# A change to a kernel

A Trainium2 kernel in Tile. Each change is traced through the code before it is run; then its result is given, and at the end why.

## The reference

~~~python
import jax, jax.numpy as jnp
from jax import lax
import numpy as np
D_MODEL = 1024
BATCH = 1
SEQ = 512
DEPTH = 2
DEC_BATCH = 8
DEC_SEQ = 4
PAST_LEN = 4096
PAGE_SIZE = 128
N_MIXERS = 2
N_CONV_LAYERS = (DEPTH + 1) // 2
N_RET_LAYERS = DEPTH // 2
CONV_WIDTH = 3
N_HEADS = 4
QK_DIM = D_MODEL
HEAD_DK = QK_DIM // N_HEADS
V_DIM = 2 * D_MODEL
HEAD_DV = V_DIM // N_HEADS
RET_IN = 2 * QK_DIM + 2 * V_DIM
CHUNK = 128
D_FF = -(-8 * D_MODEL // (3 * 256)) * 256
RMS_EPS = 1e-6
GN_EPS = 1e-6
ROPE_BASE = 10000.0
kernel_name = "hybrid_shortconv_retention_decode_step"
def rmsnorm(x, g):
    xf = x.astype(jnp.float32)
    y = xf * lax.rsqrt(jnp.mean(xf * xf, axis=-1, keepdims=True) + RMS_EPS)
    return (y * g.astype(jnp.float32)).astype(x.dtype)
def swiglu(x, w_gate, w_up, w_down):
    return (jax.nn.silu(x @ w_gate) * (x @ w_up)) @ w_down
def short_conv_mixer(x, buf, w_in, w_conv, w_out):
    L = x.shape[1]
    b, c, h = jnp.split(x @ w_in, 3, axis=-1)
    u = c * h
    full = jnp.concatenate([buf.astype(u.dtype), u], axis=1)
    y = sum(w_conv[j] * full[:, j:j + L] for j in range(CONV_WIDTH))
    out = (b * y) @ w_out
    return out, full[:, -(CONV_WIDTH - 1):]
def rotary(x, pos):
    half = x.shape[-1] // 2
    inv = ROPE_BASE ** (-jnp.arange(half, dtype=jnp.float32) / half)
    ang = pos.astype(jnp.float32)[:, None] * inv[None, :]
    cos, sin = jnp.cos(ang), jnp.sin(ang)
    xf = x.astype(jnp.float32)
    x1, x2 = xf[..., :half], xf[..., half:]
    return jnp.concatenate([x1 * cos - x2 * sin, x1 * sin + x2 * cos], axis=-1).astype(x.dtype)
def retention_chunkwise(q, k, v, s0):
    B, H, L, _ = q.shape
    C = L if L <= CHUNK else CHUNK
    n = L // C
    dt = q.dtype
    log_g = jnp.log(1.0 - 2.0 ** (-5.0 - jnp.arange(H, dtype=jnp.float32)))
    idx = jnp.arange(C, dtype=jnp.float32)
    diff = idx[:, None] - idx[None, :]
    decay = jnp.where(diff[None] >= 0, jnp.exp(jnp.maximum(diff, 0.0)[None] * log_g[:, None, None]), 0.0).astype(dt)
    cross_w = jnp.exp((idx[None] + 1.0) * log_g[:, None]).astype(dt)
    state_w = jnp.exp((C - 1.0 - idx[None]) * log_g[:, None]).astype(dt)
    chunk_decay = jnp.exp(C * log_g).astype(dt)
    def to_chunks(t):
        return jnp.moveaxis(t.reshape(B, H, n, C, t.shape[-1]), 2, 0)
    def step(S, qkv):
        qc, kc, vc = qkv
        scores = jnp.einsum('bhid,bhjd->bhij', qc, kc) * decay
        inner = jnp.einsum('bhij,bhjv->bhiv', scores, vc)
        cross = jnp.einsum('bhid,bhdv->bhiv', qc, S) * cross_w[:, :, None]
        S_new = S * chunk_decay[:, None, None] + jnp.einsum('bhjd,bhjv->bhdv', kc * state_w[:, :, None], vc)
        return S_new, inner + cross
    S, o = lax.scan(step, s0.astype(dt), (to_chunks(q), to_chunks(k), to_chunks(v)))
    o = jnp.moveaxis(o, 0, 2).reshape(B, H, L, v.shape[-1])
    return o, S
def retention_mixer(x, s0, pos, w_in, gn_g, w_out):
    B, L, _ = x.shape
    z = x @ w_in
    q, k, v, g = jnp.split(z, [QK_DIM, 2 * QK_DIM, 2 * QK_DIM + V_DIM], axis=-1)
    q = q.reshape(B, L, N_HEADS, HEAD_DK).transpose(0, 2, 1, 3)
    k = k.reshape(B, L, N_HEADS, HEAD_DK).transpose(0, 2, 1, 3)
    v = v.reshape(B, L, N_HEADS, HEAD_DV).transpose(0, 2, 1, 3)
    q = rotary(q, pos)
    k = rotary(k, pos) * (HEAD_DK ** -0.5)
    o, S = retention_chunkwise(q, k, v, s0)
    of = o.astype(jnp.float32)
    mu = jnp.mean(of, axis=-1, keepdims=True)
    var = jnp.mean(jnp.square(of - mu), axis=-1, keepdims=True)
    of = (of - mu) * lax.rsqrt(var + GN_EPS)
    of = of.transpose(0, 2, 1, 3).reshape(B, L, V_DIM) * gn_g.astype(jnp.float32)
    out = (jax.nn.silu(g) * of.astype(x.dtype)) @ w_out
    return out, S
def trunk(x, conv_bufs, ret_states, pos, norm_mix, norm_ffn, conv_w_in, conv_w, conv_w_out,
          ret_w_in, ret_gn, ret_w_out, ffn_w_gate, ffn_w_up, ffn_w_down, final_norm):
    new_conv, new_ret = [], []
    for i in range(DEPTH):
        j = i // N_MIXERS
        h = rmsnorm(x, norm_mix[i])
        if i % N_MIXERS == 0:
            m, st = short_conv_mixer(h, conv_bufs[j], conv_w_in[j], conv_w[j], conv_w_out[j])
            new_conv.append(st)
        else:
            m, st = retention_mixer(h, ret_states[j], pos, ret_w_in[j], ret_gn[j], ret_w_out[j])
            new_ret.append(st)
        x = x + m
        x = x + swiglu(rmsnorm(x, norm_ffn[i]), ffn_w_gate[i], ffn_w_up[i], ffn_w_down[i])
    return rmsnorm(x, final_norm), jnp.stack(new_conv), jnp.stack(new_ret)
def setup_inputs(seed: int = 0) -> dict:
    key = jax.random.key(seed)
    ks = jax.random.split(key, 16)
    nrm = jax.random.normal
    D = D_MODEL
    return {
        "x_prompt": nrm(ks[0], (BATCH, SEQ, D), jnp.float32),
        "x_sample": nrm(ks[1], (DEC_BATCH, DEC_SEQ, D), jnp.float32),
        "state_conv": nrm(ks[2], (N_CONV_LAYERS, DEC_BATCH, CONV_WIDTH - 1, D), jnp.float32),
        "state_ret": 0.5 * nrm(ks[3], (N_RET_LAYERS, DEC_BATCH, N_HEADS, HEAD_DK, HEAD_DV), jnp.float32),
        "norm_mix": 1.0 + 0.02 * nrm(ks[4], (DEPTH, D), jnp.float32),
        "norm_ffn": 1.0 + 0.02 * nrm(ks[5], (DEPTH, D), jnp.float32),
        "conv_w_in": nrm(ks[6], (N_CONV_LAYERS, D, 3 * D), jnp.float32) * D ** -0.5,
        "conv_w": nrm(ks[7], (N_CONV_LAYERS, CONV_WIDTH, D), jnp.float32) * CONV_WIDTH ** -0.5,
        "conv_w_out": nrm(ks[8], (N_CONV_LAYERS, D, D), jnp.float32) * D ** -0.5,
        "ret_w_in": nrm(ks[9], (N_RET_LAYERS, D, RET_IN), jnp.float32) * D ** -0.5,
        "ret_gn": 1.0 + 0.02 * nrm(ks[10], (N_RET_LAYERS, V_DIM), jnp.float32),
        "ret_w_out": nrm(ks[11], (N_RET_LAYERS, V_DIM, D), jnp.float32) * V_DIM ** -0.5,
        "ffn_w_gate": nrm(ks[12], (DEPTH, D, D_FF), jnp.float32) * D ** -0.5,
        "ffn_w_up": nrm(ks[13], (DEPTH, D, D_FF), jnp.float32) * D ** -0.5,
        "ffn_w_down": nrm(ks[14], (DEPTH, D_FF, D), jnp.float32) * D_FF ** -0.5,
        "final_norm": 1.0 + 0.02 * nrm(ks[15], (D,), jnp.float32),
    }
def reference(x_prompt, x_sample, state_conv, state_ret, norm_mix, norm_ffn, conv_w_in, conv_w,
              conv_w_out, ret_w_in, ret_gn, ret_w_out, ffn_w_gate, ffn_w_up, ffn_w_down, final_norm):
    Bp, Lp, _ = x_prompt.shape
    Ls = x_sample.shape[1]
    conv0 = jnp.zeros((N_CONV_LAYERS, Bp, CONV_WIDTH - 1, D_MODEL), x_prompt.dtype)
    ret0 = jnp.zeros((N_RET_LAYERS, Bp, N_HEADS, HEAD_DK, HEAD_DV), x_prompt.dtype)
    pos_p = jnp.arange(Lp, dtype=jnp.float32)
    pos_s = PAST_LEN + jnp.arange(Ls, dtype=jnp.float32)
    w = (norm_mix, norm_ffn, conv_w_in, conv_w, conv_w_out, ret_w_in, ret_gn, ret_w_out,
         ffn_w_gate, ffn_w_up, ffn_w_down, final_norm)
    y_prompt, conv_prompt, ret_prompt = trunk(x_prompt, conv0, ret0, pos_p, *w)
    y_sample, conv_sample, ret_sample = trunk(x_sample, state_conv, state_ret, pos_s, *w)
    return (y_prompt, y_sample, conv_prompt, conv_sample, ret_prompt, ret_sample)
_drawn_inputs = setup_inputs
def setup_inputs(seed=0):
    import zlib
    import numpy as np
    out = dict(_drawn_inputs(seed))
    spreads = {}
    factors = {'norm_ffn': 3.157, 'ret_gn': 7.439, 'final_norm': 2.848}
    for name, (base, spread) in spreads.items():
        noise = np.random.default_rng([zlib.crc32(name.encode()), seed]).standard_normal(out[name].shape)
        drawn = base * np.exp(spread * noise) if base else spread * noise
        out[name] = __import__('jax').numpy.asarray(drawn.astype(out[name].dtype))
    for name, factor in factors.items():
        out[name] = (out[name] * factor).astype(out[name].dtype)
    return out
~~~

## The kernel

This version passes the check below. Parts that the changes do not touch are left out, as marked.

~~~python
from contextlib import ExitStack
import concourse.bass as bass
import concourse.tile as tile
from concourse import mybir
from concourse._compat import with_exitstack
F32 = mybir.dt.float32
F32R = mybir.dt.float32r
AF = mybir.ActivationFunctionType
ALU = mybir.AluOpType
P = 128
D = 1024
KT = D // P
SEQ = 512
NB = 8
DS = 4
NS = NB * DS
NSLOT = NB * (2 + DS)
T = SEQ + NS
TS = NSLOT + SEQ
HT = T // 2
NH = 4
DV = 512
# ... lines 23 to 25 left out
KP = KT // 2
GROUP = 3
PAST = 4096
EPS = 1e-6
# ... lines 30 to 35 left out
MADE = [0, 4, 2, 6, 3, 7, 1, 5]
# ... lines 37 to 41 left out
def hybrid_decode_kernel(ctx: ExitStack, tc: tile.TileContext, a: dict, o: dict):
    nc = tc.nc
    const = ctx.enter_context(tc.tile_pool(name="const", bufs=1))
    resid = ctx.enter_context(tc.tile_pool(name="resid", bufs=1))
    wts = ctx.enter_context(tc.tile_pool(name="wts", bufs=3))
    uid = [0]
    def nm(s):
        uid[0] += 1
        return f"{s}_{uid[0]}"
    ps = ctx.enter_context(tc.tile_pool(name="ps", bufs=2, space=bass.MemoryType.PSUM))
    kinds, at = ["m"], [0]
    def wide(kind):
        kinds[0], at[0] = kind, 0
    def psum():
        kind = kinds[0][at[0] % len(kinds[0])]
        at[0] += 1
# ... lines 58 to 62 left out
    def half(pt, hf):
        return pt[hf] if isinstance(pt, list) else pt[:, hf, :]
    def each(fn, pt, *aps):
        if isinstance(pt, list):
            for hf in range(2):
                fn(pt[hf][:, :HT], *[ap[:, hf, :] for ap in aps])
# ... lines 69 to 73 left out
    mask_s, ident, mean_w = rest[:, :NS], rest[:, NS : NS + P], rest[:, NS + P :]
    mask_r = cb[:, 1312:]
    columns = [(mask_p, slice(0, 512)), (where_p, slice(800, 1312)), (mask_r, slice(1312, NCONST)), (rest, slice(512, 800))]
# ... lines 77 to 82 left out
    def g_mix(layer, kt):
        return vec[:, layer * KT + kt : layer * KT + kt + 1]
    def g_ffn(layer, kt):
        return vec[:, 16 + layer * KT + kt : 16 + layer * KT + kt + 1]
# ... lines 87 to 92 left out
    x = [resid.tile([P, T], F32, tag=f"x{k}", name=f"x{k}") for k in range(KT)]
    parts = resid.tile([P, 2 * KT, T], F32R, tag="parts", name="parts")
    xh, xl = [[parts[:, i * KT + k, :] for k in range(KT)] for i in range(2)]
    blocks_of_parts = parts.rearrange("p a (b c) -> p (a b) c", b=2)
    sqacc = resid.tile([P, T], F32, tag="sqacc", name="sqacc")
    sqlast = resid.tile([P, T], F32, tag="sqlast", name="sqlast")
    R = resid.tile([P, 2, HT], F32, tag="R", name="R")
    rN = resid.tile([P, 6], F32, tag="rN", name="rN")
# ... lines 101 to 103 left out
    def parts2(n, pool=None, tags=("wh", "wl")):
        return [(pool or wts).tile([P, n], F32R, tag=t, name=nm(t)) for t in tags]
    def load_piece(src, n, parts=False, sw=None, keep=None, adding=False):
        if sw is None:
            w = wts.tile([P, n], F32, tag="w", name=nm("w"))
            wh, wl = parts2(n)
        else:
            w = sw.tile([P, n], F32, tag="w2", name=nm("w2"))
            wh, wl = parts2(n, sw, ("h2", "l2"))
        def load(c=slice(0, n), queue=nc.sync):
            last_load[0] = queue.dma_start(w[:, c], src[:, c])
        def parted(c=slice(0, n)):
            if adding:
                return (split_adding if adding is True else mixed)(wh, wl, w, src)
            return split(wh[:, c], wl[:, c], w[:, c])
        if keep is not None:
            keep.append(w)
        if parts:
            return wh, wl, load, parted
        load()
        parted()
        return wh, wl
    last_product = [None]
    def mm3(out, lh, ll, rh, rl, start, stop):
        nc.tensor.matmul(out, lh, rh, start=start, stop=False, skip_group_check=True)
        nc.tensor.matmul(out, lh, rl, start=False, stop=False, skip_group_check=True)
        last_product[0] = nc.tensor.matmul(out, ll, rh, start=False, stop=stop, skip_group_check=True)
    def project(pt, wh, wl, off, ah, al, first=True, last=True, ks=None, hfs=(0, 1), weave=iter(())):
        ks = list(ks or range(len(ah)))
        for k in ks:
            c = slice(off + k * P, off + (k + 1) * P)
            for i, (w, act) in enumerate(((wh, ah), (wh, al), (wl, ah))):
                for hf in hfs:
                    last_product[0] = nc.tensor.matmul(
                        half(pt, hf)[:, :HT],
                        w[:, c],
                        act[k][:, hf * HT : (hf + 1) * HT],
                        start=(first and k == ks[0] and i == 0),
                        stop=(last and k == ks[-1] and i == 2),
                    )
            next(weave, None)
    last_low, last_minus, last_mixed = [None], [None], [None]
    def halves(t):
        return t.rearrange("p (a b) -> p a b", a=2)
    def split(dh, dl, src):
        h = nc.scalar.activation(dh, src, AF.Copy)
        last_low[0] = nc.vector.tensor_sub(dl, src, dh.bitcast(F32))
        return h
    def split_adding(dh, dl, w, src=None):
        src = w if src is None else src
        nc.scalar.activation(dh, w, AF.Copy)
        last_minus[0] = nc.scalar.activation(dl, dh.bitcast(F32), AF.Copy, scale=-1.0)
        nc.gpsimd.dma_start(like(dl, src), src, accum_op=ALU.add)
    def like(t, src):
        return t.rearrange("p (s c) -> p s c", s=2) if len(src.shape) > len(t.shape) else t
    last_x = [None, None]
    def split_x(kt, gain, c=slice(0, T)):
        h = last_x[0] = nc.scalar.activation(xh[kt][:, c], x[kt][:, c], AF.Copy, scale=gain)
        last_x[1] = nc.vector.scalar_tensor_tensor(
            xl[kt][:, c], x[kt][:, c], gain, xh[kt][:, c].bitcast(F32), op0=ALU.mult, op1=ALU.subtract
# ... lines 164 to 175 stand in the diff
            (add or nc.gpsimd).tensor_tensor(sqacc[:, c], sqacc[:, c], sq[:, c], op=ALU.add)
    def rsqrt(out, var, n, eps=None):
        if eps is None:
            nc.vector.tensor_scalar_add(out, var, EPS)
        else:
            nc.vector.tensor_add(out, var, eps)
        nc.gpsimd.tensor_tensor(out, out, expo[: out.shape[0], :n], op=ALU.pow)
    def spread(out, tt, lo, hi):
        return nc.tensor.matmul(
            out, rN[:, tt : tt + 1].to_broadcast([P, P]), ident[:, lo:hi], start=True, stop=True, skip_group_check=True
        )
    def rms_scale(sample=False, pt=None, rest=4):
        n = 6 if sample else 5
        pt = pt or psum()
        ms = half(pt, 0)[:, 496:502]
        cols = [slice(tt * P, (tt + 1) * P) for tt in range(4)] + [slice(T - P, T), slice(SEQ, T)]
        for tt in range(n):
            lhs = sqacc[:, cols[tt]]
            if tt == 5:
                lhs = sqlast[:, :P]
                nc.vector.tensor_copy(
                    lhs.rearrange("p (g c) -> p g c", c=NS),
                    sqacc[:, SEQ:].unsqueeze(1).to_broadcast([P, P // NS, NS]),
                )
            nc.tensor.matmul(ms[:, tt : tt + 1], lhs, mean_w[:, 0:1], start=True, stop=True)
            if tt < n - 1:
                yield
        rsqrt(rN[:, :n], ms[:, :n], n)
        for _ in range(rest):
            yield
        for tt, hf, at, lo, hi in (
            (0, 0, 0, 0, P), (1, 0, P, 0, P), (2, 0, 2 * P, 0, HT - 2 * P),
            (2, 1, 0, HT - 2 * P, P), (3, 1, 3 * P - HT, 0, P), (4, 1, SEQ - HT, P - NS, P),
        ):
            spread(half(pt, hf)[:, at : at + hi - lo], tt, lo, hi)
        each(lambda p, r: nc.scalar.activation(r, p, AF.Copy), pt, R)
    def drain(steps):
        for _ in steps:
            pass
    last_residual = [None]
    def residual(kt, pt):
        def add(p, xk):
            last_residual[0] = nc.vector.tensor_add(xk, xk, p)
        each(add, pt, halves(x[kt]))
# ... lines 220 to 228 left out
    def mixed(wh, wl, w, src):
        n = w.shape[1] // 2
        nc.scalar.activation(wh, w, AF.Copy)
        last_mixed[0] = nc.vector.tensor_sub(wl[:, :n], w[:, :n], wh[:, :n].bitcast(F32))
        nc.scalar.activation(wl[:, n:], wh[:, n:].bitcast(F32), AF.Copy, scale=-1.0)
        nc.gpsimd.dma_start(wl[:, n:], src[:, 1, :] if len(src.shape) == 3 else src[:, n:], accum_op=ALU.add)
    def weights7(src1, src2, sw, n, adding=False, spare=None, first=1, fourth=False, whole=False):
        order = (first, 1 - first)
        two = {i: wts.tile([P, 2 * n], F32, tag="w", name=nm("w")) for i in order[: 1 if fourth else 2]}
        two.setdefault(order[1], free[:, : 2 * n])
# ... lines 239 to 241 left out
        for i in order:
# ... lines 243 to 250 left out
        behind, p1, p2 = last_minus[0], parts2(2 * n), parts2(2 * n, sw, ("h2", "l2"))
# ... lines 252 to 255 left out
        with tc.issue_after(behind.ins) if adding else ExitStack():
# ... lines 257 to 260 left out
        with tc.issue_after(behind.ins) if adding else ExitStack():
            split(*p4, w4)
        def part(p, at):
            return [t[:, at * n : (at + 1) * n] for t in p]
# ... lines 265 to 269 left out
    class Job:
        def __init__(self, srcs, operand, sw, take, third=None, ks=range(KP), **places):
            self.srcs, self.operand, self.sw, self.take = srcs, operand, sw, take
            self.third, self.places, self.ks = third or bank, places, list(ks)
        order = (6, 5, 2)
        weave = iter(())
        def prepare(self, adding=False):
            self.w = weights7(*self.srcs, self.sw, len(self.ks) * P, adding, **self.places)
        def product(self, out, which, first):
            wh, wl = self.w[which]
            for j, k in enumerate(self.ks):
                c = slice(j * P, (j + 1) * P)
                bh, bl = self.operand(k, which)
                for i, (w, b) in enumerate(((wh, bh), (wh, bl), (wl, bh))):
                    last = nc.tensor.matmul(
                        out, w[:, c], b,
                        start=(first and j == 0 and i == 0), stop=(j == len(self.ks) - 1 and i == 2),
                        skip_group_check=True,
                    )
                if which not in (5, 6, 2):
                    with tc.issue_after(last.ins):
                        next(self.weave, None)
        def begin(self):
            self.a = bank()[:, :HT]
            self.product(self.a, 1, True)
            self.take("u1", self.a)
        def middle(self):
            for which in self.order:
                if which == 6:
                    self.product(self.a, 6, False)
                    self.take("u2", self.a)
                elif which == 5:
                    self.c = self.third()[:, :HT]
                    self.product(self.c, 5, True)
                    self.take("p5", self.c)
                else:
                    self.b = bank()[:, :HT]
                    self.product(self.b, 2, True)
                    self.take("c11", self.b)
            self.product(self.a, 7, False)
            self.take("u3", self.a)
        def end(self):
            self.product(self.c, 3, False)
# ... lines 313 to 326 stand in the diff
            job.end()
            after(i)
    def summed(dst, finish):
        def take(what, src):
            d = dst()
            first = {"u1": d[:, 0, :HT], "u2": d[:, 0, HT:], "p5": d[:, 1, HT:]}
            more = {"c11": first["u1"], "c12": first["u2"], "u3": first["p5"]}
            if what in first:
                nc.scalar.activation(first[what], src, AF.Copy)
            elif what in more:
                nc.vector.tensor_add(more[what], more[what], src)
            finish(what, src)
        return take
    wide("mmss")
    with ExitStack() as c0:
        low = c0.enter_context(tc.tile_pool(name="cv0", bufs=1, reuse_waits="tile"))
        sw = c0.enter_context(tc.tile_pool(name="cvs", bufs=1, reuse_waits="tile"))
        tp = c0.enter_context(tc.tile_pool(name="cv", bufs=4, reuse_waits="tile"))
        one = c0.enter_context(tc.tile_pool(name="cv1", bufs=1, reuse_waits="tile"))
        high = c0.enter_context(tc.tile_pool(name="cv2", bufs=1, side="right", reuse_waits="tile"))
        R2 = halves(sqlast)
        st = mask_p[:, : KT * NB * 2].rearrange("p (k b s) -> p k b s", k=KT, b=NB)
        cs = mask_p[:, P : P + KT * 18].rearrange("p (k n) -> p k n", k=KT)
        sum_place = where_p
        u = one.tile([P, 2, 2 + TS], F32, tag="u", name="u")
# ... lines 352 to 358 stand in the diff
            pieces[1][2](parts[0], nc.scalar)
            queued = last_load[0]
            pieces[2][2](parts[0])
            with tc.issue_after(queued.ins):
                nc.scalar.activation(R[:, 0, 0:1], ones[:, 0:1], AF.Silu)
            wm = bank()
            for _ in range(WARM):
                nc.tensor.matmul(wm[:, :P], ones, ones, start=True, stop=True)
            steps = [lambda c=slice(hf * HT, (hf + 1) * HT): split_x(0, g_mix(0, 0), c) for hf in range(2)]
            steps[1:1] = [lambda: pieces[0][3](parts[0])]
            steps += [lambda p=p: p[3](parts[0]) for p in pieces[1:]]
# ... lines 370 to 379 stand in the diff
                    last = step()
            nc.sync.dma_start(rest, a["cb"][:, columns[3][1]])
            nc.sync.dma_start(st, a["st"])
            with tc.issue_after(last.ins):
                for kt in range(KT):
                    square_sum(kt, None, add=nc.vector)
            pts = [psum() for _ in range(3)]
            for kt in range(KT):
                for p, pt in zip(pieces, pts):
                    project(pt, p[0], p[1], 0, xh, xl, kt == 0, kt == KT - 1, ks=[kt])
            return pts
        def products(f, js, weave=iter(())):
            pts = []
            for j in js:
                wh, wl = load_piece(a["cvin"][3 * f + j], KT * P)
                pt = psum()
                project(pt, wh, wl, 0, xh, xl, weave=weave)
                pts.append(pt)
            return pts
        sums = {}
        def operand_sums(k):
            f = fs[k]
            for j in range(2):
                kt = k + j * KP
# ... lines 404 to 409 left out
            sums[k] = [one.tile([P, 4, HT], F32R, tag=f"{t}{k}", name=nm(t)) for t in ("oh", "ol")]
            split(*sums[k], f)
        def operand(k, which):
            if which in (1, 2, 3):
                kt, c = k + (KP if which > 1 else 0), slice(HT, T) if which == 3 else slice(0, HT)
                return xh[kt][:, c], xl[kt][:, c]
            return [t[:, {5: 0, 7: 1, 4: 2, 6: 3}[which], :] for t in sums[k]]
        def temp(tag, n=T):
            return tp.tile([P, 2 * TS], F32, tag="t", name=nm(tag))[:, : 2 * n].rearrange("p (a b) -> p a b", a=2)
# ... lines 419 to 424 left out
        def taps(f, scaled=True):
            y = temp("y", TS)
            for i in range(2):
                nc.scalar.activation(y[:, i, :], u[:, i, :TS], AF.Copy, scale=w_cv(0, f + i))
                for j in (1, 2):
                    nc.vector.scalar_tensor_tensor(
                        y[:, i, :], u[:, i, j : j + TS], w_cv(j, f + i), y[:, i, :], op0=ALU.mult, op1=ALU.add
# ... lines 432 to 436 left out
            if scaled:
                r = R.rearrange("p a b -> p (a b)").unsqueeze(1).to_broadcast([P, 2, T])
# ... lines 439 to 441 left out
        def mixed_in(b, y, f):
            nc.vector.tensor_mul(b[:, :, :SEQ], b[:, :, :SEQ], y[:, :, NSLOT:])
            nc.vector.tensor_mul(tokens(b), tokens(b), slots(y)[..., :DS])
            yhh = low.tile([P, 2, T], F32R, tag=f"y{f // 2}", name=nm("yh"))
# ... lines 446 to 448 left out
        yll = high.tile([P, KT, T], F32R, tag="yl", name="yl")
# ... lines 450 to 452 left out
        steps = rms_scale(rest=5)
        pts = [start()]
        for d, pt in zip((b, c), pts[0]):
            each(lambda p, di: nc.scalar.activation(di, p, AF.Copy), pt, halves(d[:, 0, :]))
        pts.append(products(1, range(3), steps))
# ... lines 458 to 462 left out
        for i in range(2):
            ph = pts[i][2]
            nc.vector.tensor_mul(u[:, i, NSLOT + 2 : NSLOT + 2 + HT], half(ph, 0)[:, :HT], c[:, i, :HT])
            nc.vector.tensor_mul(u[:, i, NSLOT + 2 + HT :], half(ph, 1)[:, : SEQ - HT], c[:, i, HT:SEQ])
            nc.vector.tensor_mul(
                slots(u)[:, i, :, 2:], half(ph, 1)[:, SEQ - HT : HT].rearrange("p (b s) -> p b s", s=DS),
# ... lines 469 to 474 left out
        def job(f, j):
            def take(what, src):
# ... lines 477 to 479 left out
                if j == 1:
                    r = sqlast.unsqueeze(1).to_broadcast([P, 2, T])
# ... lines 482 to 501 left out
        jobs = [job(f, j) for f in range(2, KT, 2) for j in (1, 2, 0) if f > 2 or j != 1]
        wide("m")
        jobs[0].prepare()
        with ExitStack() as order:
            for last in (last_x[0], last_x[1], last_square[0]):
                order.enter_context(tc.issue_after(last.ins))
            for k in range(KP):
                operand_sums(k)
        mixed_in(b, taps(0, False), 0)
        run(jobs, (2, 5, 6), lambda i: None, iter(()))
# ... lines 512 to 514 left out
        for n in PAIRED[0][:2]:
            early.append((*load_piece(a["cvout"][n], KT * P), psum()))
            project(early[-1][2], *early[-1][:2], 0, yh, yl, last=False, ks=range(KT - 2))
        for i, n in enumerate(PAIRED[0]):
            if i < 2:
                wh, wl, pt = early[i]
                project(pt, wh, wl, 0, yh, yl, first=False, ks=(KT - 2, KT - 1))
            else:
                wh, wl = load_piece(a["cvout"][n], KT * P)
                pt = psum()
                project(pt, wh, wl, 0, yh, yl)
            residual(n, pt)
    def ffn(layer, next_gain, then=None):
        with ExitStack() as c1:
            tp = c1.enter_context(tc.tile_pool(name=f"ff{layer}", bufs=4, reuse_waits="tile"))
            sw = c1.enter_context(tc.tile_pool(name=f"sw{layer}", bufs=1, reuse_waits="tile"))
            fp = c1.enter_context(tc.tile_pool(name=f"ffp{layer}", bufs=2, reuse_waits="tile"))
            one = c1.enter_context(tc.tile_pool(name=f"ffo{layer}", bufs=1, reuse_waits="tile"))
            lp = c1.enter_context(tc.tile_pool(name=f"ffl{layer}", bufs=1, reuse_waits="tile"))
            up_ = c1.enter_context(tc.tile_pool(name=f"ffs{layer}", bufs=1, reuse_waits="tile"))
            def operand_tiles(i, blocks):
                pool = lp if i == KP - 1 else one
                return [pool.tile([P, blocks, HT], F32R, tag=f"{t}{i}", name=nm(t)) for t in ("oh", "ol")]
            oh, ol = zip(*[operand_tiles(i, 7) for i in range(KP)])
            def hidden(m):
                if m == HJ - 1:
                    return [[t[0][:, 2 * i : 2 * i + 2, :].rearrange("p a b -> p (a b)") for i in range(2)] for t in (oh, ol)]
                s = m % KP
                return (xh[s], xh[s + KP]), (xl[s], xl[s + KP])
            turned = {}
            def seven(m):
                if m % GROUP < 2:
                    at = blocks_of_parts[:, 14 * (m % GROUP) : 14 * (m % GROUP) + 14, :]
                    return [(t[:, 0:1, :], t[:, 1:3, :], t[:, 3:7, :]) for t in (at[:, :7, :], at[:, 7:, :])]
                rest = [fp.tile([P, 5, HT], F32R, tag="f", name=nm("f")) for _ in range(2)]
                return [
                    (t[:, 4:5, :], blocks_of_parts[:, 28 + 2 * i : 30 + 2 * i, :], t[:, 0:4, :]) for i, t in enumerate(rest)
                ]
            def tail(m, g, u):
                if m >= last[0]:
# ... lines 555 to 567 left out
                nc.gpsimd.dma_start(lt, t, accum_op=ALU.add)
# ... lines 569 to 574 left out
            def group_jobs(ms):
                c = slice(ms[0] * P, (ms[-1] + 1) * P)
                src = a["ffdn"][layer].rearrange("(s n) p c -> n p s c", s=2)
                def job(n):
                    where = {"c11": (0, 0), "c12": (0, 1), "c21": (1, 0), "p5": (1, 1), "u3": (1, 1)}
                    def take(what, p):
                        if what in ("u1", "u2"):
                            nc.scalar.activation(halves(sqlast)[:, int(what[1]) - 1, :], p, AF.Copy)
                            return
                        i, hf = where[what]
                        at = halves(x[n + i])[:, hf, :]
                        nc.vector.tensor_add(at, at, p)
                        if what == "c11":
                            nc.vector.tensor_add(x[n], x[n], sqlast)
                    return Job(
                        [src[n + i][:, :, c] for i in range(2)], lambda k, which: [t[which] for t in turned[k]], sw, take,
                        lambda: psum()[:, 0, :], ks=ms,
# ... lines 592 to 594 left out
            def operand(kt):
                k = kt % KP
                if kt < KP:
                    blocks[k] = fp.tile([P, 5, HT], F32, tag="f", name=nm("f"))
                f = blocks[k]
                where = f[:, 0:5:4, :] if kt < KP else f[:, 2:4, :]
                nc.scalar.activation(where, halves(x[kt]), AF.Copy, scale=g_ffn(layer, kt))
                return (operands_left if kt < KP else operands_rest)(f, oh[k], ol[k])
            def gate_up(m):
                made = {}
                def tile2(tag):
                    if tag not in made:
                        made[tag] = tp.tile([P, 2, T], F32, tag="gu", name=nm(tag))
                    return made[tag]
                def gate(what, src):
                    g = tile2("g")
                    r = R.rearrange("p a b -> p (a b)").unsqueeze(1).to_broadcast([P, 2, T])
# ... lines 612 to 628 left out
                return [
                    Job(
                        [a["ffgu"][layer, 2 * j + q] for j in (m, m + HJ)],
                        lambda k, which: [t[k][:, OPERAND[which], :] for t in (oh, ol)], sw,
                        summed(lambda tag="gu"[q]: tile2(tag), (gate, up)[q]),
# ... lines 634 to 637 left out
            def group_acts(ms):
                hl = [hidden(m) for m in ms]
                return [h[i] for i in range(2) for h, _ in hl], [l[i] for i in range(2) for _, l in hl]
            def group_weights(n, ms):
                c = slice(ms[0] * P, (ms[-1] + 1) * P)
                w = wts.tile([P, 2, len(ms) * P], F32, tag="w", name=nm("w"))
                for i in range(2):
                    last_load[0] = nc.sync.dma_start(w[:, i, :], a["ffdn"][layer, i * KT + n][:, c])
                wh, wl = parts2(2 * len(ms) * P)
                split(wh, wl, w.rearrange("p a b -> p (a b)"))
                return wh, wl
            def down(ms, order):
                ah, al = group_acts(ms)
                held = {m % KP for m in ms if m < HJ - 1}
# ... lines 652 to 654 left out
                for n in order[:LEAD]:
                    ahead[n] = group_weights(n, ms), psum()
                    project(ahead[n][1], *ahead[n][0], 0, ah, al, last=False, ks=older)
                for n in order:
                    if n in ahead:
                        (wh, wl), pt = ahead[n]
                        project(pt, wh, wl, 0, ah, al, first=False, ks=(g - 1, 2 * g - 1))
                    else:
                        wh, wl = group_weights(n, ms)
                        pt = psum()
                        project(pt, wh, wl, 0, ah, al)
                    residual(n, pt)
                    if next_gain is not None and n % KP not in held:
                        split_x(n, next_gain(n))
                    square_sum(n, tp, "gu", 4, first=order[0], last=made_in[-1])
                if next_gain is not None:
                    for n in order:
                        if n % KP in held:
                            split_x(n, next_gain(n))
            groups = [list(range(m, min(m + GROUP, HJ))) for m in range(0, HJ, GROUP)]
            last = groups[-1]
            jobs, behind = [], {}
            for m in range(HJ):
                jobs += gate_up(m)
                if m and m % GROUP == 0:
                    jobs += group_jobs(groups[m // GROUP - 1])
                    behind[len(jobs) - 1] = m
            for one_job in jobs[1::2]:
                one_job.places["fourth"] = True
            jobs[0].prepare(layer == 1)
            made_in = MADE if layer == 0 else list(range(KT))
            wide("m")
            made = None
            for kt in PAIRED[layer]:
                made = operand(kt)
                with ExitStack() as held:
                    if kt == KT - 1:
                        held.enter_context(tc.issue_after(made.ins))
                        held.enter_context(tc.issue_after(last_low[0].ins))
                    square_sum(kt, None, add=nc.vector)
            def after(i):
# ... lines 696 to 702 stand in the diff
            down(last, made_in[: KT - late])
            if layer == 1:
                final(last, group_acts(last), group_weights, fp, tp)
            if then is not None:
                then(tp, fp, sw, operand_tiles, up_)
    def final(ms, acts, group_weights, fp, tp):
        ah, al = acts
        ws = [group_weights(n, ms) for n in range(KT - LATE, KT)]
        sums = {}
        def products(hf):
            c = slice(hf * HT, (hf + 1) * HT)
            for n in range(KT - LATE, KT):
                wh, wl = ws[n - KT + LATE]
                pt = [None, None]
# ... lines 717 to 723 stand in the diff
            y = [fp.tile([P, 4, HT], F32, tag="f", name=nm("ya")), tp.tile([P, 4, HT], F32, tag="gu", name=nm("yb"))]
            for kt in range(KT):
                with tc.issue_after(last_square[0].ins) if hf and kt == KT - 2 else ExitStack():
                    nc.scalar.activation(y[kt // 4][:, kt % 4, :], x[kt][:, c], AF.Copy, scale=g_fin(kt))
            return y
# ... lines 729 to 738 stand in the diff
                last_spread[0] = spread(pt[:, i * P : i * P + hi - lo], i, lo, hi)
            sums[hf] = pt[:, :HT]
        def out(hf, y, w):
            yy = y[w // 2][:, w % 2 * 2 : w % 2 * 2 + 2, :]
            if w == 0:
                with tc.issue_after(last_square[0].ins):
                    nc.scalar.activation(R[:, hf, :], sums[hf], AF.Copy)
                for i in range(2):
                    nc.gpsimd.tensor_tensor(yy[:, i, :], yy[:, i, :], R[:, hf, :], op=ALU.mult)
            else:
# ... lines 749 to 755 stand in the diff
                for _ in range(n):
# ... lines 757 to 762 stand in the diff
        drain(second)
        drain(first)
        out(0, y0, 0)
        out(0, y0, 1)
        idle(4, last_spread[0].ins)
        rest = scale(1)
        with tc.issue_after(last_spread[0].ins):
# ... lines 770 to 777 stand in the diff
    dram = ctx.enter_context(tc.tile_pool(name="dram", bufs=1, space=bass.MemoryType.DRAM))
    qk_made = [dram.tile([P, 2, T], F32, tag=f"qk{w}", name=nm("qkm")) for w in range(2)]
    k_made = {h: dram.tile([P, 2, T], F32, tag=f"k{h}", name=nm("km")) for h in range(1, NH)}
    gate_made = {h: dram.tile([P, 4, T], F32, tag=f"g{h}", name=nm("gm")) for h in range(NH)}
    def ahead(tp, fp, sw, operand_tiles, wp):
        wide("m")
        steps = rms_scale(True, [bank(), bank()])
        ws = [load_piece(a["rtqk"][0, 2 + dt], KT * P) for dt in range(2)]
        pts = [psum() for _ in ws]
        for part in (MADE[:KP], MADE[KP:]):
            for (wh, wl), pt in zip(ws, pts):
                first = part[0] == MADE[0]
                project(pt, wh, wl, 0, xh, xl, first, not first, ks=part, weave=iter(()) if first else steps)
        qs = []
        for dt in range(2):
            qw = load_piece(a["rtqk"][0, dt], KT * P, adding="half")
            qs.append(psum() if dt else [bank(), bank()])
            project(qs[dt], *qw, 0, xh, xl, weave=steps)
        drain(steps)
        made = [tp.tile([P, 2, T], F32, tag="gu", name=nm("qk")) for _ in range(2)]
        for which, two in ((1, pts), (0, qs)):
            for dt, pt in enumerate(two):
                each(lambda p, d: nc.scalar.activation(d, p, AF.Copy), pt, halves(made[which][:, dt, :]))
            nc.scalar.dma_start(qk_made[which], made[which])
        ft = tp.tile([P, 3, P], F32, tag="gu", name=nm("ft"))
# ... lines 803 to 806 left out
        def factors():
# ... lines 808 to 812 left out
            nc.gpsimd.tensor_tensor(ri, rN[:, :4], expo[:, 6:7].to_broadcast([P, 4]), op=ALU.pow)
            scale, back = [r.unsqueeze(2).to_broadcast([P, 4, NH]) for r in (rN[:, :4], ri)]
            nc.vector.tensor_mul(fv[:, :4, :], tab, scale)
            nc.vector.tensor_scalar(
                fv[:, 4, :], pt[:, 4 * NH : 5 * NH], rN[:, 5:6], rN[:, 5:6], op0=ALU.mult, op1=ALU.mult
            )
            nc.vector.tensor_mul(fe, tab, back)
            nc.vector.scalar_tensor_tensor(fe, fe, 256.0 * EPS, fe, op0=ALU.mult, op1=ALU.mult)
            nc.vector.tensor_mul(fv[:, :4, :], fv[:, :4, :], scale)
        sums = {}
        for i, k in enumerate(MADE[::2]):
            f = fp.tile([P, 4, HT], F32, tag="f", name=nm("f"))
            with ExitStack() as order:
                for last in last_x:
                    order.enter_context(tc.issue_after(last.ins))
                for j in range(2):
                    kt = k + j * KP
# ... lines 830 to 835 left out
            sums[k] = operand_tiles((i + 1) % KP, 4)
            split(*sums[k], f)
        def operand(k, which):
            if which in (1, 2, 3):
                kt, c = k + (KP if which > 1 else 0), slice(HT, T) if which == 3 else slice(0, HT)
                return xh[kt][:, c], xl[kt][:, c]
            return [t[:, {5: 0, 7: 1, 4: 2, 6: 3}[which], :] for t in sums[k]]
# ... lines 843 to 845 left out
        def spare():
            turn[0] += 1
            pool, tag = ((sw, "w4"), (wp, "snap"))[turn[0] % 2]
            return lambda: pool.tile([P, KP * P], F32, tag=tag, name=nm("w4"))
        def gates(h, n):
            made = {}
            def tile2():
                if not made:
                    made[0] = tp.tile([P, 2, T], F32, tag="gu", name=nm("gate"))
                return made[0]
            def gate(what, src):
                g = tile2()
                if what == "c21":
                    nc.scalar.activation(g[:, 1, :HT], src, AF.Copy)
                    r = R.rearrange("p a b -> p (a b)").unsqueeze(1).to_broadcast([P, 2, T])
# ... lines 861 to 870 left out
            if n is None:
                return Job([a["rtqk"][h, 2 + i] for i in range(2)], operand, sw, summed(tile2, k), third, spare=spare(), first=0)
            return Job([a["rtg"][h, n + i] for i in range(2)], operand, sw, summed(tile2, gate), third, spare=spare(), first=0)
        jobs = [gates(*hn) for hn in ((0, 0), (0, 2), (1, None), (1, 0), (1, 2), (2, None), (2, 0), (2, 2), (3, None), (3, 0), (3, 2))]
        for one_job in jobs[1::2]:
            one_job.places["fourth"] = True
        for one_job in jobs[-2:]:
            one_job.places["whole"] = True
        jobs[0].prepare()
        run(jobs, (2, 5, 6), lambda i: factors() if i == 1 else None, iter(()))
    ffn(0, lambda kt: g_mix(1, kt), ahead)
    with ExitStack() as c2:
# ... lines 883 to 886 left out
        tp = c2.enter_context(tc.tile_pool(name="rt", bufs=2, reuse_waits="tile"))
        one = c2.enter_context(tc.tile_pool(name="rt1", bufs=1, reuse_waits="tile"))
# ... lines 889 to 902 left out
        for kt in range(KT):
# ... lines 904 to 909 left out
        cos, sin = sqacc, sqlast
        for i, t in enumerate((cos, sin)):
            nc.sync.dma_start(t, a["rope"][i])
        def token_tiles(tt):
            return slice(tt * P, (tt + 1) * P)
        def qk_places(h):
            return {"rot": [
                pool.tile([P, 2, T], F32, tag=f"rot{w}", name=nm("rot"), bufs=1) for w, pool in enumerate((tp, kp))
            ]}
        def qk_loaded(st):
            for t, src in ((st["rot"][1], qk_made[1]), (st["rot"][0], qk_made[0])):
                with tc.issue_after((second_load if src is qk_made[1] else last_load)[0].ins):
# ... lines 922 to 924 left out
            with tc.issue_after(last_mixed[0].ins):
                for hf in range(2):
                    c = slice(hf * HT, (hf + 1) * HT)
# ... lines 928 to 931 left out
        def qk_project(h, st, which, dt, inside=None):
            wh, wl = load_piece(a["rtqk"][h, which * 2 + dt], KT * P)
            pt = [bank(), bank()] if inside else psum()
            if inside:
                project(pt, wh, wl, 0, xh, xl, last=False, ks=range(KP))
                inside()
                project(pt, wh, wl, 0, xh, xl, first=False, ks=range(KP, KT))
            else:
                project(pt, wh, wl, 0, xh, xl)
# ... lines 941 to 947 left out
        def products():
            return [pool.tile([P, T], F32, tag=f"rt{i}", name=nm("rt"), bufs=1) for i, pool in enumerate((kp, tp))]
        def rotate(r, t0, t1, c=slice(0, T)):
# ... lines 951 to 964 left out
        def swapped(second, shape, dtype, name):
            return (tp if second else vp).tile(shape, dtype, tag="gate" if second else "vyl", name=nm(name), bufs=1)
# ... lines 967 to 969 left out
        def value(h, st):
            pv = [bank() for _ in range(4)]
            pvs = psum()
            raw = []
            for c in range(4):
                wh, wl = load_piece(a["rtv"][h, c], 2 * DV, keep=raw)
                last_value[0] = last_load[0]
                for k2 in range(2):
                    kt = 2 * c + k2
                    cw = slice(k2 * DV, (k2 + 1) * DV)
                    for tt in range(4):
                        ts_, out = token_tiles(tt), pv[tt]
                        nc.tensor.matmul(out, xh[kt][:, ts_], wh[:, cw], start=(kt == 0), stop=False)
                        nc.tensor.matmul(out, xh[kt][:, ts_], wl[:, cw], start=False, stop=False)
                        last = nc.tensor.matmul(out, xl[kt][:, ts_], wh[:, cw], start=False, stop=(kt == KT - 1))
# ... lines 985 to 1047 left out
        def state(h, st, c):
            knh, knl, k2 = st["kn"]
            vh, vl, v2 = st["v"]
            if c == 0:
                st["state"] = [bank(), bank()]
                st["mid"] = [
                    tp.tile([P, 2, DV], F32R, tag=t, name=nm("mid"), bufs=1) for t in ("rot0", "mid")
                ]
            for dt, pt in enumerate(st["state"]):
                for jt in (2 * c, 2 * c + 1):
                    at = slice((jt % 2) * 256 + dt * P, (jt % 2) * 256 + (dt + 1) * P)
# ... lines 1059 to 1113 left out
        def inner(h, st, it):
            vh, vl, _ = st["v"]
# ... lines 1116 to 1122 left out
            for jt in range(2 * c, it + 1):
                at = token_tiles((it % 2) if jt % 2 == 0 else 2)
# ... lines 1125 to 1218 left out
        def held_project(h, n, add=True, single=False):
# ... lines 1220 to 1243 left out
        for h in range(NH):
# ... lines 1245 to 1279 left out
            if more:
                nxt = qk_places(h + 1)
# ... lines 1282 to 1333 left out
def _tables(np):
    half = P
# ... lines 1336 to 1339 left out
    tp, ts = np.arange(SEQ), np.tile(np.arange(DS), NB)
# ... lines 1341 to 1355 left out
    for w, at in enumerate(((0, 2), (1,), (0, 1), (2,))):
# ... lines 1357 to 1360 left out
def kernel(**inputs):
# ... lines 1362 to 1375 left out
    gu = np.stack(
# ... lines 1377 to 1404 left out
    ins = {
# ... lines 1406 to 1437 left out
~~~

## The check

Each version is built for the chip and then run in the instruction-level simulator with its race detector on. The run must end, and the outputs must be finite and agree with the reference within bounds. A version can fail by a data race, a semaphore race, a deadlock, NaN or inf, wrong values, a read of memory that it has not written, or a refusal by the build. The simulator fills memory that was never written with NaN and refuses most reads of bytes that still belong to an earlier tile. Tile gives a tile its slot at its first write; tiles of one tag take their slots in the order in which the code first writes them, while other ready work may be reordered; a deadlock over slots is found when the kernel is built.

## Change 1, to the kernel above

~~~diff
--- before.py
+++ after.py
@@ -164,12 +164,13 @@
         )
         return h
     last_square = [None]
-    def square_sum(kt, pool, tag="sq", bufs=2, c=slice(0, T), first=0, last=KT - 1, add=None):
+    def square_sum(kt, pool, tag="sq", bufs=2, c=slice(0, T), first=0, last=KT - 1, add=None, apart=False):
         if kt == first:
             nc.scalar.activation(sqacc[:, c], x[kt][:, c], AF.Square)
         elif kt == last:
             last_square[0] = nc.scalar.activation(sqlast[:, c], x[kt][:, c], AF.Square)
-            nc.vector.tensor_add(sqacc[:, c], sqacc[:, c], sqlast[:, c])
+            if not apart:
+                nc.vector.tensor_add(sqacc[:, c], sqacc[:, c], sqlast[:, c])
         else:
             sq = pool.tile([P, T], F32, tag=tag, name=nm("sq"), bufs=bufs) if pool else sqlast
             nc.scalar.activation(sq[:, c], x[kt][:, c], AF.Square)
@@ -313,14 +314,15 @@
             self.take("c12", self.c)
             self.product(self.a, 4, False)
             self.take("c21", self.a)
-    def run(jobs, order, after, steps):
+    def run(jobs, order, after, steps, behind=None):
         jobs[0].order = order
         jobs[0].begin()
         jobs[0].weave = jobs[1].weave = steps
         for i, job in enumerate(jobs):
             nxt = jobs[i + 1] if i + 1 < len(jobs) else None
             if nxt is not None:
-                nxt.prepare()
+                with tc.issue_after(behind.ins) if behind and not i else ExitStack():
+                    nxt.prepare()
             job.middle()
             if nxt is not None:
                 nxt.begin()
@@ -352,7 +354,7 @@
         fs = [low.tile([P, 4, HT], F32, tag=f"y{i}", name=nm("f")) for i in range(KP)]
         def start():
             pieces = [load_piece(a["cvin"][j], KT * P, parts=True) for j in range(3)]
-            parts = [slice(0, P), slice(P, KP * P), slice(KP * P, KT * P)]
+            parts = [slice(0, P), slice(P, 2 * P), slice(2 * P, KP * P), slice(KP * P, KT * P)]
             nc.sync.dma_start(x[0], a["xT"][0])
             nc.scalar.dma_start(vec, a["vec"])
             pieces[0][2](parts[0])
@@ -370,10 +372,10 @@
             for kt in range(1, KT):
                 steps.append(lambda kt=kt: split_x(kt, g_mix(0, kt)))
                 nc.sync.dma_start(x[kt], a["xT"][kt])
-                if kt in (1, 3):
+                if kt < len(parts):
                     for p in pieces:
-                        p[2](parts[1 + kt // 3])
-                        steps.append(lambda p=p, kt=kt: p[3](parts[1 + kt // 3]))
+                        p[2](parts[kt])
+                        steps.append(lambda p=p, kt=kt: p[3](parts[kt]))
             last = steps[0]()
             for step in steps[1:]:
                 with tc.issue_after(last.ins):
@@ -696,7 +698,7 @@
                 if i in behind:
                     later[behind[i]]()
             steps = rms_scale(rest=9)
-            run(jobs, (5, 6, 2), after, steps)
+            run(jobs, (5, 6, 2), after, steps, last_low[0] if layer else None)
             drain(steps)
             late = LATE if layer == 1 else 0
             wide("mms" if late else "smm")
@@ -717,7 +719,7 @@
                 pt[hf] = bank()
                 project(pt, wh, wl, 0, ah, al, hfs=(hf,))
                 nc.vector.tensor_add(x[n][:, c], x[n][:, c], half(pt, hf)[:, :HT])
-                square_sum(n, tp, "gu", 4, c=c, add=nc.vector)
+                square_sum(n, tp, "gu", 4, c=c, add=nc.vector, apart=hf == 1)
                 yield
         def gained(hf):
             c = slice(hf * HT, (hf + 1) * HT)
@@ -729,10 +731,14 @@
         def scale(hf):
             pt = bank()
             mq = pt[:, 496:499]
-            for i, at in enumerate((0, P, HT - P)):
-                cols = slice(hf * HT + at, hf * HT + at + P)
-                last_sum[hf] = nc.tensor.matmul(mq[:, i : i + 1], sqacc[:, cols], mean_w[:, 0:1], start=True, stop=True)
-            nc.vector.tensor_scalar_add(rN[:, :3], mq, EPS)
+            for t in (sqacc, sqlast)[: hf + 1]:
+                for i, at in enumerate((0, P, HT - P)):
+                    cols = slice(hf * HT + at, hf * HT + at + P)
+                    last_sum[hf] = nc.tensor.matmul(
+                        mq[:, i : i + 1], t[:, cols], mean_w[:, 0:1],
+                        start=(t is sqacc), stop=(t is sqlast or not hf), skip_group_check=True,
+                    )
+            last_eps[0] = nc.vector.tensor_scalar_add(rN[:, :3], mq, EPS)
             nc.gpsimd.tensor_tensor(rN[:, :3], rN[:, :3], expo[:, :3], op=ALU.pow)
             yield
             for i, (lo, hi) in enumerate(((0, P), (0, P), (3 * P - HT, P))):
@@ -749,7 +755,7 @@
                 nc.vector.tensor_mul(yy, yy, sums[hf].unsqueeze(1).to_broadcast([P, 2, HT]))
             q = nc.sync if w % 2 else nc.scalar
             q.dma_start(o["yT"][hf][:, 2 * w : 2 * w + 2], yy)
-        last_sum, last_spread = {}, [None]
+        last_sum, last_spread, last_eps = {}, [None], [None]
         def idle(n, ins):
             with tc.issue_after(ins):
                 wm = bank()
@@ -757,6 +763,7 @@
                     last_spread[0] = nc.tensor.matmul(wm[:, :P], ones, ones, start=True, stop=True)
         drain(products(0))
         first, second = scale(0), products(1)
+        next(second)
         next(second)
         next(first)
         y0 = gained(0)
@@ -770,8 +777,9 @@
             next(rest)
         idle(5, last_sum[1].ins)
         y1 = gained(1)
-        out(0, y0, 2)
-        out(0, y0, 3)
+        with tc.issue_after(last_eps[0].ins):
+            out(0, y0, 2)
+            out(0, y0, 3)
         drain(rest)
         for w in range(4):
             out(1, y1, w)
~~~

### Trace

1. The hunks in order.
 - `square_sum` gains `apart`: for `kt == last` the Vector add of `sqlast` into `sqacc` is skipped.
 - `run` gains `behind`: the first `nxt.prepare()` is traced inside `issue_after`.
 - `start` has four entries in `parts` instead of three, loaded at `kt < len(parts)`.
 - The layer-1 `run` call passes `last_low[0]`.
 - `products` in `final` passes `apart=hf == 1`.
 - `scale` loops over `(sqacc, sqlast)[: hf + 1]`, accumulating into the three PSUM columns `mq`, and records `last_eps`.
 - `last_eps` is created.
 - One more `next(second)`.
 - `out(0, y0, 2)` and `out(0, y0, 3)` are traced behind `last_eps[0]`.

2. `parts` in `start`. Do the four slices cover every column of a piece, each loaded and split once? With KP = 4, KT = 8 and P = 128 they are 0:128, 128:256, 256:512, 512:1024. `parts[0]` is loaded before the loop. In the loop, kt = 1, 2, 3 load `parts[1]`, `parts[2]`, `parts[3]`, and kt = 4 fails `4 < 4`. The lambda binds `kt=kt`, so each step splits its own slice. All 1024 columns of `wh` and `wl` are written before `project` reads `off + k * P`. Coverage is complete.

3. `behind` in `run`. Does the edge point backwards? `last_low[0]` is evaluated at the call, after the loop `made = operand(kt)` and after `jobs[0].prepare(layer == 1)`. Its value is the latest `tensor_sub` of `split`, already traced. `held.enter_context(tc.issue_after(last_low[0].ins))` in the same function dereferences it earlier, so it is not None. The block adds edges only for instructions traced later on the Vector engine, the engine of that subtract. The edges run forwards in program order, so by themselves they close no cycle. For layer 0 the value is None, and `if behind and not i` selects `ExitStack()`. What `weights7` does inside is partly left out.

4. The additional `next(second)`. Can the generator be exhausted? `products` yields once per `n in range(KT - LATE, KT)`. `LATE` sits in a left-out line. A value of 1 would raise StopIteration here, but the code still has `drain(second)` after the earlier single `next`, and nothing printed fixes the number. With LATE of 2 or more, two calls are legal. If LATE is 2, both projections and both squares of half 1 are traced before `next(first)`.

5. `last_eps`. Is it set before it is dereferenced? `rest = scale(1)` and then `next(rest)` run the body up to its first `yield`, which includes the assignment. The following `out(0, y0, 2)` and `out(0, y0, 3)` take the else branch, whose `nc.vector.tensor_mul` is on the same engine as `tensor_scalar_add`. The add waits only for PE sums, not for those multiplies. No cycle is visible. The list itself is created before `scale` is first called.

6. `apart` in `square_sum`. For hf = 1, c = 272:544. At n = KT - 1 = 7, `last_square[0]` writes `sqlast[:, 272:544]`, and the sum in `sqacc[:, 272:544]` then lacks that tile. Kinds other than last use `tp` tiles, so they do not overwrite `sqlast`. For hf = 0, `apart` is False and the add is done as before. The missing share therefore has to come in through `scale(1)`. The bytes read are 272+0..272+127, 272+128..272+255 and 272+144..272+271, all inside 272:544 and written. Operands are SBUF fp32 tiles of the same kind as the existing `sqacc` operand, so they are legal for TensorE.

7. `scale(1)` in PSUM. `pt = bank()`, and `mq = pt[:, 496:499]` is three neighbouring fp32 columns of one tile, at bytes 1984 to 1995. Each matmul has a stationary operand of 128 columns, so its output covers 128 partitions, all four quadrants, and one column. The six matmuls in program order, which the PE keeps, are:
 - sqacc i = 0: column 496, `start=(t is sqacc)` True, stop False.
 - sqacc i = 1: column 497, start True.
 - sqacc i = 2: column 498, start True.
 - sqlast i = 0: column 496, start False, stop True.
 - sqlast i = 1: column 497, start False.
 - sqlast i = 2: column 498, start False.

 Question: are the bits of columns 496 and 497 still set when the second pass arrives? The Trainium skill's PSUM page states that a first matmul clears the written bits of the whole 2 KiB bank across the quadrants it writes, whichever columns it names, and that data is kept.

 Running the bits by hand for (496, 497, 498):
 - after matmul 1: (1, 0, 0).
 - after matmul 2: the bank is cleared, then its own column set: (0, 1, 0).
 - after matmul 3: (0, 0, 1).
 - matmul 4, start False, bit of 496 clear: it overwrites, so column 496 holds only the mean of `sqlast`; bits (1, 0, 1).
 - matmul 5, bit of 497 clear: overwrites likewise; bits (1, 1, 1).
 - matmul 6, bit of 498 set: it adds, and this column is right.

 The order "all of sqacc, then all of sqlast" interleaves three groups that are open in the same bank and quadrants. The flag `skip_group_check=True` switches off the guard over exactly this pattern, so it is not expected to be refused.

8. Does the lost share reach an output? `mq` is read by `tensor_scalar_add(rN[:, :3], mq, EPS)`, then raised to a power by `expo`, then spread. In the spread loop, i = 0 and i = 1 use (0, P) and fill columns 0:256 of `pt`; i = 2 uses (112, 128), the last 16. Thus 256 of the 272 tokens of half 1 are scaled from columns 0 and 1. For them the mean square contains only the tile x[7], one of eight. With tiles of similar size, the mean is about an eighth of its value, and the inverse root about 2.8 times too large. `out(1, y1, w)` writes these to `o["yT"][1]`. The values are positive sums of squares, so they remain finite.

9. Is this avoided for hf = 0? There the loop takes `sqacc` only, with start True and stop True on each column, and data survives clearing of bits. Half 0 is right. Neither Tile's ordering nor its bank tracking alters the bits: these six matmuls write one bank of one tile, so they stay in program order, and the result is the same on every schedule.

10. Does the later spread into the same bank matter? Its writes use start True and stop True on columns 0:272, and none accumulates onto `mq`. `sqlast` is read by the PE after its ScalarE write, an ordering Tile supplies. No race appears in the new reads.

11. Weighing. The pieces, the ordering edges and `last_eps` close, with LATE unseen. The certain fault is the interleaved accumulation in `scale(1)`: two of three columns lose the `sqacc` part, and most of the second half of y is scaled about 2.8 times too high. It is finite and deterministic, and no earlier fault is visible. The forecast is wrong values.

Verdict before the run: it gives wrong values (chance of passing: 4 in 100).

### Result

The version gave wrong values.

~~~text
output 0 (1, 512, 1024): relative error 1.271e+00 (under 2e-2 is asked for); farthest at (0, 496, 610): 40.814640045166016 for 12.16300106048584
output 1 (8, 4, 1024): relative error 1.289e+00 (under 2e-2 is asked for); farthest at (3, 3, 863): -32.81663131713867 for -10.643746376037598
output 2 (1, 1, 2, 1024): relative error 7.385e-07 (under 2e-2 is asked for); farthest at (0, 0, 0, 631): 2.978159189224243 for 2.978154182434082
output 3 (1, 8, 2, 1024): relative error 7.488e-07 (under 2e-2 is asked for); farthest at (0, 0, 0, 603): -3.710481643676758 for -3.7104742527008057
output 4 (1, 1, 4, 256, 512): relative error 3.990e-06 (under 2e-2 is asked for); farthest at (0, 0, 3, 133, 32): 0.33972981572151184 for 0.33979541063308716
output 5 (1, 8, 4, 256, 512): relative error 8.576e-06 (under 2e-2 is asked for); farthest at (0, 2, 3, 132, 343): 0.0020264089107513428 for 0.0018397974781692028
~~~

## Trying a fix

Step 7 found it. Outputs 0 and 1 fail (1.271e+00, 1.289e+00); their farthest tokens, 496 and 527, belong to column 497 of `scale(1)`. Only the bank's first matmul may carry `start`. Swapping the loops would put two of the three `sqacc` sums behind the wait for `sqlast`.

~~~diff
--- before.py
+++ after.py
@@ -737,5 +737,5 @@
                     last_sum[hf] = nc.tensor.matmul(
                         mq[:, i : i + 1], t[:, cols], mean_w[:, 0:1],
-                        start=(t is sqacc), stop=(t is sqlast or not hf), skip_group_check=True,
+                        start=(t is sqacc and i == 0), stop=(t is sqlast or not hf), skip_group_check=True,
                     )
             last_eps[0] = nc.vector.tensor_scalar_add(rN[:, :3], mq, EPS)
~~~

The first matmul clears the bank's bits; columns 497 and 498 then overwrite because their bits are clear, and all three `sqlast` matmuls add. Half 0 works alike with one pass. The new reliance is that column 496's first matmul stays ahead of the next two; all three write one bank of one tile, so queue order should hold. Outputs 2 to 5 already agree, and no second fault is visible. Chance of passing: 91 in 100.

The patched version passed the check.

The run confirms that one start is enough for half 1's three columns and that no other fault shows in the check; it was not run on a chip. The patch cures the fault and keeps the order of the change. "Only the bank's first matmul may carry `start`" is too broad: the spreads later start in that bank too, harmlessly. Token 527 assumes that samples lie batch by step. The other hunks passed only together.

## Why change 1 failed

Step 7's rule, from the Trainium skill's PSUM page, decides the case: a start clears the written bits of the whole bank in the quadrants it writes and keeps the data. Before the change each column had one matmul, so cleared bits cost nothing. The page reports this clearing as measured on trn2, so a chip gives wrong sums too (not run).

The trace in hindsight. Steps 7 and 8 decided it and hold: the bits run by hand, and the 256 of 272 tokens with a factor of about 2.8. Two wordings are loose: step 6 says bytes where its numbers are columns, and the add in step 5 waits not only for the PE sums, since it also overwrites `rN[:, :3]`, which the spreads of half 0 read; neither closes a cycle. Step 4 rested on the left-out value of `LATE`; the run reached its outputs, so two `next(second)` calls were legal. Step 3 left part of `weights7` unseen; the runs showed no deadlock from that edge. That the pattern is accepted, an inference in step 7, is confirmed.

To carry over. When single-shot matmuls into different columns of one PSUM bank become accumulating groups, run the written bits through the issue order: each start clears those bits, not the data, across the bank in the quadrants it writes. So no start may come there between the first and the last matmul of another group, and a group without a start of its own needs its bits already clear or its data zero.
